# A change to a kernel

A Trainium2 kernel in raw Bass. Each change is traced through the code before it is run; then its result is given, and at the end why.

## The inputs

From the reference program:

~~~python
D_MODEL = 2048
BATCH = 1
SEQ = 256
DEPTH = 2
N_MIXERS = 2
RMS_EPS = 1e-6
LN_EPS = 1e-5
CONV_WIDTH = 31
DA_HEADS = 8
DA_HEAD_DIM = D_MODEL // (2 * DA_HEADS)
DA_V_DIM = 2 * DA_HEAD_DIM
ROPE_THETA = 500000.0
ROT_DIM = DA_HEAD_DIM // 4
Q_BLOCK = 128
D_FF = 5504
FFN_CONV_WIDTH = 3
N_CONF = (DEPTH + 1) // 2
N_ATTN = DEPTH // 2
kernel_name = "hybrid_conformer_diffattn_convffn"
_drawn_inputs = setup_inputs
def setup_inputs(seed: int = 0) -> dict:
    key = jax.random.key(seed)
    ks = jax.random.split(key, 32)
    f32 = jnp.float32
    D, F = D_MODEL, D_FF
    def nrm(k, shape, scale):
        return jax.random.normal(k, shape, f32) * scale
    x = jax.random.normal(ks[0], (BATCH, SEQ, D), f32)
    positions = jnp.broadcast_to(jnp.arange(SEQ, dtype=jnp.int32)[None, :], (BATCH, SEQ))
    return {
        "x": x,
        "positions": positions,
        "norm_mix": 1.0 + nrm(ks[1], (DEPTH, D), 0.01),
        "norm_ffn": 1.0 + nrm(ks[2], (DEPTH, D), 0.01),
        "norm_final": 1.0 + nrm(ks[3], (D,), 0.01),
        "conv_w_in": nrm(ks[4], (N_CONF, D, 2 * D), D ** -0.5),
        "conv_b_in": nrm(ks[5], (N_CONF, 2 * D), 0.01),
        "conv_dw": nrm(ks[6], (N_CONF, CONV_WIDTH, D), CONV_WIDTH ** -0.5),
        "conv_dw_b": nrm(ks[7], (N_CONF, D), 0.01),
        "conv_ln_g": 1.0 + nrm(ks[8], (N_CONF, D), 0.01),
        "conv_ln_b": nrm(ks[9], (N_CONF, D), 0.01),
        "conv_w_out": nrm(ks[10], (N_CONF, D, D), D ** -0.5),
        "conv_b_out": nrm(ks[11], (N_CONF, D), 0.01),
        "attn_w_qkv": nrm(ks[12], (N_ATTN, D, 2 * DA_HEADS * DA_HEAD_DIM * 2 + DA_HEADS * DA_V_DIM), D ** -0.5),
        "attn_lq1": nrm(ks[13], (N_ATTN, DA_HEAD_DIM), 0.1),
        "attn_lk1": nrm(ks[14], (N_ATTN, DA_HEAD_DIM), 0.1),
        "attn_lq2": nrm(ks[15], (N_ATTN, DA_HEAD_DIM), 0.1),
        "attn_lk2": nrm(ks[16], (N_ATTN, DA_HEAD_DIM), 0.1),
        "attn_subln_g": 1.0 + nrm(ks[17], (N_ATTN, DA_V_DIM), 0.01),
        "attn_w_o": nrm(ks[18], (N_ATTN, DA_HEADS * DA_V_DIM, D), (DA_HEADS * DA_V_DIM) ** -0.5),
        "ffn_w_gate": nrm(ks[19], (DEPTH, D, F), D ** -0.5),
        "ffn_w_up": nrm(ks[20], (DEPTH, D, F), D ** -0.5),
        "ffn_dw": nrm(ks[21], (DEPTH, FFN_CONV_WIDTH, F), FFN_CONV_WIDTH ** -0.5),
        "ffn_dw_b": nrm(ks[22], (DEPTH, F), 0.01),
        "ffn_w_down": nrm(ks[23], (DEPTH, F, D), F ** -0.5),
    }
def setup_inputs(seed=0):
    import zlib
    import numpy as np
    out = dict(_drawn_inputs(seed))
    spreads = {}
    factors = {'norm_mix': 5.653,
     'norm_ffn': 6.009,
     'norm_final': 34.613,
     'conv_b_in': 5.719,
     'conv_ln_g': 5.95,
     'conv_ln_b': 5.543,
     'conv_b_out': 9.286,
     'attn_lq1': 64.0,
     'attn_lk1': 51.52,
     'attn_subln_g': 64.0,
     'ffn_dw_b': 8.0,
     'conv_dw_b': 6.0,
     'attn_lq2': 5.556,
     'attn_lk2': 6.058}
    for name, (base, spread) in spreads.items():
        noise = np.random.default_rng([zlib.crc32(name.encode()), seed]).standard_normal(out[name].shape)
        drawn = base * np.exp(spread * noise) if base else spread * noise
        out[name] = __import__('jax').numpy.asarray(drawn.astype(out[name].dtype))
    for name, factor in factors.items():
        out[name] = (out[name] * factor).astype(out[name].dtype)
    return out
~~~

## The kernel

This version passes the check below. Parts that the changes do not touch are left out, as marked.

~~~python
from contextlib import ExitStack
import numpy as np
import concourse.bass as bass
from concourse import mybir
P = 128
F32 = mybir.dt.float32
F32R = mybir.dt.float32r
I32 = mybir.dt.int32
ALU = mybir.AluOpType
ACT = mybir.ActivationFunctionType
AX = mybir.AxisListType
HEADS = 8
# ... lines 13 to 17 left out
STAGES = 4
# ... lines 19 to 31 left out
def transform_rows(taps, block=128):
# ... lines 33 to 49 left out
    for h in range(2):
        part = slice(h * m, (h + 1) * m)
        out[:, h, 0:m] = forward[part, taps - 1:n].T
        out[0:m, 2 + h, :] = inverse[part, taps - 1:n]
        for copy in range(3):
            out[32 * copy + 33 - taps:32 * copy + 32, 4 + h, 0:m] = forward[part, 0:taps - 1].T
        for copy in range(3):
            out[32 * copy:32 * copy + taps, 6 + h, 0:m] = kernel[part, taps - 1 - np.arange(taps)].T
    out[m, 2, :] = 1.0
    return out.astype(np.float32)
class Steps:
    def __init__(self, engine, sem):
        self.engine, self.sem, self.base, self.i, self.per, self.k = engine, sem, 0, 0, 0, 0
# ... lines 63 to 68 left out
    def mark(self, instruction):
        instruction.then_inc(self.sem, 1)
# ... lines 71 to 74 left out
    def wait(self, k=None):
        self.engine.wait_ge(self.sem, self.value(self.k if k is None else k))
def trunk(nc, x_in, positions, norm_mix, norm_ffn, norm_final, conv_w_in, conv_b_in, conv_dw, conv_dw_b,
          conv_ln_g, conv_ln_b, conv_w_out, conv_b_out, attn_w_qkv, attn_lq1, attn_lk1, attn_lq2, attn_lk2,
          attn_subln_g, attn_w_o, ffn_w_gate, ffn_w_up, ffn_dw, ffn_dw_b, ffn_w_down, rope_rows, dft_rows, out):
    _, T, D = x_in.shape
    F = ffn_w_gate.shape[2]
    STACK = conv_dw.shape[0]
    TAPS = STACK // 3 - 1
    FTAPS = ffn_dw.shape[1]
    KD, KF, TB = D // P, F // P, T // P
# ... lines 86 to 90 left out
    assert T == 256 and TB == 2 and KD == 16 and D == HEADS * 2 * P and F % P == 0 and KF % 2 == 1
    WIDE = 4 * P
    KB = BLOCK_TILES // 4
    CH = D // WIDE
    ND = (KF + KB - 1) // KB
    NB = {"conv_in": KD // KB, "conv_out": KD // KB, "down0": ND, "v": KD // KB, "wo": KD // KB, "down1": ND}
    B, C = {}, {}
    blocks = units = 0
    for name, nb, ncks in [("conv_in", 2 * CH * KD // KB, 2 * CH * TB), ("conv_out", CH * KD // KB, CH * TB), ("up0", 2 * KF, 2 * KF),
                           ("down0", CH * ND, CH * TB), ("qk", 2 * KD, 2 * KD), ("v", CH * KD // KB, CH * TB),
                           ("wo", CH * KD // KB, CH * TB), ("up1", 2 * KF, 2 * KF), ("down1", CH * ND, CH * TB)]:
        B[name], C[name] = blocks, units
        blocks, units = blocks + nb, units + ncks
    BLOCKS = blocks
    ORDER = {name: [(c, j) for c in range(2 * CH if name == "conv_in" else CH) for j in range(NB[name])] for name in NB}
    for name in ("conv_out", "wo"):
        early = [(c, j) for j in range(NB[name] - 1) for c in range(2)] if name == "conv_out" else \
            [(c, j) for c in range(2) for j in range(NB[name] - 1)]
        ORDER[name][:2 * NB[name]] = early + [(c, NB[name] - 1) for c in range(2)]
    ENDS = {name: {ORDER[name].index((c, NB[name] - 1)): c for c in range(CH)} for name in NB}
    SHORT = {B[name] + ND * c + ND - 1 for name in ("down0", "down1") for c in range(CH)}
    def depth(n):
        return KF - KB * (ND - 1) if n in SHORT else KB
# ... lines 114 to 120 stand in the diff
    GATE = {"up0": 0, "up1": KF}
    BATCH = 1
    OPER, n = {}, 0
    for name, count in [("x", KD), ("norm", KD // BATCH), ("conv_out", KD), ("up0", KF), ("down0", KD), ("attn", KD),
                        ("wo", KD), ("up1", KF)]:
        OPER[name], n = n, n + count
    OPER["end"] = n
    STAT = {name: n for n, name in enumerate(["input", "conv_out", "down0", "wo", "down1"])}
    with ExitStack() as ctx:
        def sb(name, shape, dt=F32, stack=ctx):
            return stack.enter_context(nc.sbuf_tensor("sb_" + name, shape, dt))
        def sem(name):
            return ctx.enter_context(nc.semaphore(name))
        sb("lead", [P, 224])
        stage = sb("stage", [P, STAGES, BLOCK_TILES * P])
        w_hi = sb("w_hi", [P, PIECES, BLOCK_TILES // 2 * P], F32R)
        w_lo = sb("w_lo", [P, PIECES, BLOCK_TILES // 2 * P], F32R)
        resid = sb("resid", [P, TB, D])
        early_mem = ExitStack()
        bias_rows = sb("bias_rows", [P, D], stack=early_mem)
        gain_rows = sb("gain_rows", [P, D], stack=early_mem)
# ... lines 142 to 178 left out
        in_rows = sb("in_rows", [P, 2, 2, WIDE], stack=conv_mem)
        tap_rows = sb("tap_rows", [P, 2, D], stack=conv_mem)
        dft_hi = sb("dft_hi", [P, 6, P], F32R, stack=conv_mem)
        dft_lo = sb("dft_lo", [P, 6, P], F32R, stack=conv_mem)
        conv = sb("conv", [P, TB, D], stack=conv_mem)
        prev_op = sb("prev_op", [STACK, WIDE], F32R, stack=conv_mem)
        prev_dft = sb("prev_dft", [STACK, 2, P], F32R, stack=conv_mem)
        rows_c = sb("rows_c", [2 * KD + 2, P], stack=conv_mem)
        rows_n = sb("rows_n", [2 * KD, P], stack=conv_mem)
        rows_f = sb("rows_f", [2 * KF, FTAPS + 1, P], stack=conv_mem)
        pos_i = sb("pos_i", [ROT, T], I32, stack=conv_mem)
        turns_2pi = sb("turns_2pi", [ROT, T], stack=conv_mem)
        conv_mem.close()
        start_mem = ExitStack()
        lam_rows = sb("lam_rows", [P, 4, P], stack=start_mem)
        lam_prod = sb("lam_prod", [P, 2, P], stack=start_mem)
        lam_sum = sb("lam_sum", [P, 8], stack=start_mem)
        lam_exp = sb("lam_exp", [P, 8], stack=start_mem)
# ... lines 197 to 203 stand in the diff
        taps_op = sb("taps_op", [STACK, D], F32R, stack=start_mem)
        assert TAPS - 1 <= 32 and STACK == 3 * 32
        start_mem.close()
        attn_mem = ExitStack()
        heads_op = sb("heads_op", [P, KD, 2 * T], F32R, stack=attn_mem)
        probs_t = sb("probs_t", [P, HEADS, 3 * P], stack=attn_mem)
        qk_t = sb("qk_t", [P, 4, T], stack=attn_mem)
        rot = sb("rot", [ROT, 2, T], stack=attn_mem)
        score = sb("score", [P, 2, 3 * P], stack=attn_mem)
        expo = sb("expo", [P, 2, 3 * P], stack=attn_mem)
        probs = sb("probs", [P, 3 * P], stack=attn_mem)
        negl = sb("negl", [P, 3 * P], stack=attn_mem)
        maxes = sb("maxes", [P, 4], stack=attn_mem)
        biases = sb("biases", [P, 4], stack=attn_mem)
        sums = sb("sums", [P, 4], stack=attn_mem)
        recips = sb("recips", [P, 4], stack=attn_mem)
        lam_rec = sb("lam_rec", [P, 2], stack=attn_mem)
        table = sb("table", [P, T], stack=attn_mem)
# ... lines 222 to 231 left out
        tile_landed = [sem(f"tile_landed{q}") for q in range(2)]
        half_landed = sem("half_landed")
        x_first, first_hi, first_lo, rows_done = map(
            sem, ["x_first", "first_hi", "first_lo", "rows_done"])
        landed = [sem(f"landed{s}") for s in range(STAGES)]
        x_loaded = [sem(f"x_loaded{h}") for h in range(X_PARTS)]
        par_d_loaded, par_c_loaded, par_f_loaded, rope_loaded, lam_loaded, stored = map(
            sem, ["par_d_loaded", "par_c_loaded", "par_f_loaded", "rope_loaded", "lam_loaded", "stored"])
        hi_ready, lo_ready, pieces_done = map(sem, ["hi_ready", "lo_ready", "pieces_done"])
        evacuated = sem("evacuated")
        corr_ready = sem("corr_ready")
        gate_ready, gate_acted = sem("gate_ready"), sem("gate_acted")
        value_ready, operand_hi, operand_ready = map(sem, ["value_ready", "operand_hi", "operand_ready"])
        squared, sq_ready, root_ready, diag_row_ready, stat_ready, rms_ready = map(
            sem, ["squared", "sq_ready", "root_ready", "diag_row_ready", "stat_ready", "rms_ready"])
        resid_turned = sem("resid_turned")
        bias_loaded, gain_loaded, gained, const_ready = map(sem, ["bias_loaded", "gain_loaded", "gained", "const_ready"])
        consts_ready = sem("consts_ready")
        par_turned, par_kept = sem("par_turned"), sem("par_kept")
# ... lines 251 to 256 stand in the diff
            sem, ["gate_opened", "glu_ready", "glu_high", "glu_split", "forward_done"])
        prod_ready, prod_high, prod_split, inverse_done, conv_kept = map(
            sem, ["prod_ready", "prod_high", "prod_split", "inverse_done", "conv_kept"])
        ln_ready, ln_rooted, ln_scaled, ln_turned, ln_silu = map(
            sem, ["ln_ready", "ln_rooted", "ln_scaled", "ln_turned", "ln_silu"])
        qk_ready, scored, biased, exped, prob_ready, prob_turned, prob_kept = map(
            sem, ["qk_ready", "scored", "biased", "exped", "prob_ready", "prob_turned", "prob_kept"])
        o_ready, o_squared, o_summed, o_stat, o_root, o_normed = map(
            sem, ["o_ready", "o_squared", "o_summed", "o_stat", "o_root", "o_normed"])
        angle_ready, angle_abs, angle_acted, lam_summed, lam_exped = map(
            sem, ["angle_ready", "angle_abs", "angle_acted", "lam_summed", "lam_exped"])
        row_scaled = [sem(f"row_scaled{b}") for b in range(TB)]
        third_scaled = sem("third_scaled")
        tail_scaled = [sem(f"tail_scaled{b}") for b in range(TB)]
        dve_step, pool_step = sem("dve_step"), sem("pool_step")
        def tiled(w):
            return w.rearrange("(k p) (c n) -> p k c n", p=P, n=P)
        def rows_of(w):
# ... lines 275 to 278 left out
        w_out_r, v_r, w_o_r = rows_of(conv_w_out[0]), rows_of(attn_w_qkv[0][:, 2 * D:3 * D]), rows_of(attn_w_o[0])
# ... lines 280 to 284 left out
        def _(sp):
            def load(i, n, view, k0, tiles, chunk):
                per, first = n
                sp.wait_ge(lo_ready, 2 * per * i + 2 * (first - STAGES) + 2)
                slot = first % STAGES
                sp.dma_start(stage[:, slot, 0:tiles * P].rearrange("p (k n) -> p k n", n=P),
                             view[:, k0:k0 + tiles, chunk, :]).then_inc(landed[slot], 16)
            def wide(name, view, between=None):
                for at, (c, j) in enumerate(ORDER[name]):
                    n = B[name] + at
                    sp.wait_ge(lo_ready, 2 * (n - STAGES) + 2)
                    sp.dma_start(stage[:, n % STAGES, 0:WIDE * depth(n)].rearrange("p (k n) -> p k n", n=WIDE),
                                 view[:, KB * j:KB * j + depth(n), WIDE * c:WIDE * (c + 1)]
                                 ).then_inc(landed[n % STAGES], 16)
# ... lines 299 to 304 left out
            def up(base, layer):
                with sp.Fori(0, KF // 2) as i:
                    up_turn(i, base, layer)
                up_turn(KF // 2, base, layer, 1)
            def conv_in_block(at):
                c, j = ORDER["conv_in"][at]
                first = WIDE * (c // 2) + (0 if c % 2 else D)
                if at >= STAGES:
                    sp.wait_ge(lo_ready, 2 * (at - STAGES) + 2)
                dst = stage[:, at % STAGES, :].rearrange("p (k n) -> p k n", n=WIDE)
                at_half = KB // 2 if at == 0 else 0
                if at_half:
                    sp.dma_start(dst[:, 0, :], w_in_r[:, 0, first:first + WIDE]).then_inc(tile_landed[0], 16)
                    load_x(2 * P, D // X_PARTS).then_inc(x_loaded[0], 16)
                if at == 1:
                    at_half = KB // 2
                    sp.dma_start(dst[:, 0:at_half, :], w_in_r[:, KB * j:KB * j + at_half, first:first + WIDE]
                                 ).then_inc(half_landed, 16)
                sp.dma_start(dst[:, at_half:KB, :], w_in_r[:, KB * j + at_half:KB * (j + 1), first:first + WIDE]
                             ).then_inc(landed[at % STAGES], 16)
            def load_in_rows(c):
                cols = slice(WIDE * c, WIDE * (c + 1))
                for n, v in enumerate((conv_b_in[0:1, D:2 * D], conv_b_in[0:1, 0:D])):
                    sp.dma_start(in_rows[:, c % 2, n, :], v[:, cols].to_broadcast([P, WIDE])
                                 ).then_inc(in_rows_loaded, 16)
            def load_dw_bias(c):
                if c == 0:
                    sp.wait_ge(prod_cleared, 1)
                else:
                    sp.wait_ge(prod_split, 4 * c)
                for b in range(TB):
                    sp.dma_start(prod[HALF:ROWS, 2 * b, :], conv_dw_b[0:1, WIDE * c:WIDE * (c + 1)]
                                 ).then_inc(dw_bias_loaded, 16)
            def load_x(begin, end):
                return sp.dma_start(resid[:, :, begin:end], x_in[0].rearrange("(b p) d -> p b d", p=P)[:, :, begin:end])
            width = D // X_PARTS
            load_x(0, 2 * P).then_inc(x_first, 16)
            conv_in_block(0)
            for h in range(1, X_PARTS):
                load_x(h * width, (h + 1) * width).then_inc(x_loaded[h], 16)
                conv_in_block(h)
            conv_in_block(STAGES)
            sp.dma_start(rope_c[:, :], rope_rows).then_inc(rope_loaded, 16)
# ... lines 348 to 354 stand in the diff
            load_in_rows(1)
            for v, at in ((conv_ln_g, 0), (conv_ln_b, KD), (attn_subln_g, 2 * KD)):
                v = v[0].rearrange("(c p) -> c p", p=P)
                sp.dma_start(rows_c[at:at + v.shape[0], :], v).then_inc(par_c_loaded, 16)
            for n, v in enumerate((attn_lq1, attn_lq2, attn_lk1, attn_lk2)):
                sp.dma_start(lam_rows[:, n, :], v[0:1, :].to_broadcast([P, P])).then_inc(lam_loaded, 16)
            for layer in range(2):
                sp.dma_start(rows_f[layer * KF:(layer + 1) * KF, 0:FTAPS, :],
# ... lines 363 to 370 stand in the diff
                    c = 2 + (at - 19) // 8
                    sp.wait_ge(evacuated, BANKS + 4 * (c - 1))
                    load_in_rows(c)
            load_dw_bias(CH - 1)
            def load_bias():
                sp.wait_ge(pieces_done, 2 * B["conv_out"])
                sp.dma_start(bias_rows[:, :], conv_b_out[0:1, :].to_broadcast([P, D])).then_inc(bias_loaded, 16)
            wide("conv_out", w_out_r, load_bias)
            up(B["up0"], 0)
            wide("down0", down_r[0])
            with sp.Fori(0, HEADS) as i:
                for j in range(4):
                    load(i, (4, B["qk"] + j), w_qkv_v, 0, KD, 2 * i + j % 2 + j // 2 * KD)
            wide("v", v_r)
            wide("wo", w_o_r)
            up(B["up1"], 1)
            def load_gain():
                sp.wait_ge(pieces_done, 2 * B["down1"])
                sp.dma_start(gain_rows[:, :], norm_final.rearrange("(b d) -> b d", b=1).to_broadcast([P, D])
# ... lines 390 to 392 left out
            pieces = ((0, tail_scaled[0], slice(D - WIDE, D)), (0, row_scaled[0], slice(0, D - WIDE)),
                      (1, third_scaled, slice(D - 2 * WIDE, D - WIDE)), (1, row_scaled[1], slice(0, D - 2 * WIDE)),
                      (1, tail_scaled[1], slice(D - WIDE, D)))
            for b, scaled_rows, cols in pieces:
                sp.wait_ge(scaled_rows, 1)
                sp.dma_start(out_v[b][:, cols], resid[:, b, cols]).then_inc(stored, 16)
            sp.wait_ge(stored, 16 * len(pieces))
# ... lines 400 to 439 left out
        def _(act):
            act.dma_start(rows_d[:, :], norm_mix.rearrange("l (c p) -> (l c) p", p=P)).then_inc(par_d_loaded, 16)
            act.dma_start(stage[:, 0, WIDE:2 * WIDE], conv_w_in[0][P:2 * P, D:D + WIDE]).then_inc(tile_landed[1], 16)
            def warm_up(func, at=0):
                nc.scalar.activation(warm[:, at:at + 1], const[:, 0:1], func)
            def hi(i, n, h):
# ... lines 446 to 449 left out
                elif h == 0 or first < 2:
                    act.wait_ge(landed[first % STAGES], 16 * (per // STAGES * i + first // STAGES + 1))
                if 2 * first + h >= PIECES:
                    act.wait_ge(pieces_done, 2 * per * i + 2 * first + h + 1 - PIECES)
                nc.scalar.activation(w_hi[:, (2 * first + h) % PIECES, 0:size],
                                     stage[:, first % STAGES, off:off + size], ACT.Copy).then_inc(hi_ready, 1)
            def hi_tile(q):
                act.wait_ge(tile_landed[q], 16)
                nc.scalar.activation(w_hi[:, 0, WIDE * q:WIDE * (q + 1)], stage[:, 0, WIDE * q:WIDE * (q + 1)],
                                     ACT.Copy).then_inc(hi_ready if q else first_hi, 1)
            def copy_corr(i, base_block, block_n, chunk_n, corr_n):
                act.wait_ge(pieces_done, 2 * 4 * i + 2 * (base_block + block_n) + 2)
                nc.scalar.activation(corr[:, chunk_n % BANKS, :], acc[:, chunk_n % BANKS, T:2 * T],
                                     ACT.Copy).then_inc(corr_ready, 1)
            def operand(i, dst, src, scale, oper):
                nc.scalar.activation(dst, src, ACT.Copy, scale=scale).then_inc(operand_hi, 1)
# ... lines 466 to 471 left out
            def rms_root(n):
                act.wait_ge(sq_ready, n + 1)
                nc.scalar.activation(row_scale[:, n, :], sq_sum[:, n, :], ACT.Sqrt, bias=const[:, 0:1],
                                     scale=1.0 / D).then_inc(root_ready, 1)
            def x_hi(q, part=range(4)):
                for k in [4 * q + f for f in part]:
# ... lines 478 to 489 left out
            def glu_hi(c):
                for b in range(TB):
                    act.wait_ge(glu_ready, TB * c + b + 1)
                    if c:
                        act.wait_ge(forward_done, 4 * (c - 1) + 2 * b + 2)
                    nc.scalar.activation(glu_op[:, b, 0, :], value_t[b], ACT.Copy).then_inc(glu_high, 1)
                act.wait_ge(glu_ready, TB * c + 1)
                for at in (0, 64):
                    nc.scalar.activation(prev_op[at:at + 32, :], value_t[0][P - 32:P, :], ACT.Copy).then_inc(prev_high, 1)
            def prod_hi(c, b):
                if c:
                    if b == 0:
                        act.wait_ge(inverse_done, TB * (c - 1) + 1)
                    else:
                        act.wait_ge(inverse_done, TB * c)
                for m in range(2):
                    act.wait_ge(prod_ready, 4 * c + 2 * b + m + 1)
                    if b == 0 and m == 0:
                        act.wait_ge(dw_bias_loaded, 16 * TB * (c + 1))
                    nc.scalar.activation(prod_op[0:ROWS, b, m, 0, :], prod[0:ROWS, 2 * b + m, :], ACT.Copy).then_inc(prod_high, 1)
            def keep_conv(c, b, banks, at_bank=0):
                act.wait_ge(inverse_done, TB * c + b + 1)
                if (c, b) == (CH - 1, TB - 1):
# ... lines 513 to 522 stand in the diff
                                     aux[0:HALF, n % BANKS, :], ACT.Copy).then_inc(taps_kept, 1)
            act.wait_ge(par_kept, 1)
            act.wait_ge(const_ready, 3)
            warm_up(ACT.Square)
            for q in range(2):
                x_hi(0, [q])
                hi_tile(q)
            hi(0, (0, 0), 1)
            x_hi(0, [2, 3])
            x_hi(1)
            hi(0, (0, 1), 0)
            hi(0, (0, 1), 1)
            for at in range(len(ORDER["conv_in"]) - 1):
                c, j = divmod(at, 8)
                hi(0, (0, at + 2), 0)
                if at in (2, 3):
                    x_squares(2 * (at - 2))
                    x_squares(2 * (at - 2) + 1)
                if at == X_PARTS:
                    taps_hi()
# ... lines 543 to 545 left out
                for n in TAP_TURNS.get(at, ()):
# ... lines 547 to 550 left out
                if at == 7:
                    act.wait_ge(dft_loaded, 16)
                    nc.scalar.activation(dft_hi[:, 0:4, :], dft_in[:, 0:4, :], ACT.Copy).then_inc(dft_high, 1)
                    nc.scalar.activation(prev_dft[:, :, :], dft_in[0:STACK, 4:6, :], ACT.Copy).then_inc(dft_high, 1)
# ... lines 555 to 583 left out
            def norm_quarter(q):
                for k in range(4 * q, 4 * q + 4):
# ... lines 586 to 591 left out
                    nc.scalar.activation(conv_op[:, k, 0:T], corr[:, k % BANKS, :], ACT.Copy).then_inc(operand_hi, 1)
# ... lines 593 to 624 left out
            def up_turn(i, name, layer, first=None, pairs=2):
                for e in range(pairs):
# ... lines 627 to 632 left out
                    elif first is None:
# ... lines 634 to 651 left out
            def exps(i):
                for e in range(2):
                    for b in range(TB):
                        if e == 0 and b == 0:
                            act.wait_ge(biased, i)
                        lo, up_ = (0, P) if b == 0 else (P, 3 * P)
                        nc.scalar.activation(expo[:, e, lo:up_], score[:, e, lo:up_], ACT.Exp,
                                             bias=biases[:, 2 * e + b:2 * e + b + 1], scale=SCALE,
                                             accum_out=sums[:, 2 * e + b:2 * e + b + 1]).then_inc(exped, 1)
            def keep_probs(i):
                act.wait_ge(prob_turned, i)
                nc.scalar.activation(probs_t[:, i - 1, :], aux[:, 2, 0:3 * P], ACT.Copy).then_inc(prob_kept, 1)
# ... lines 664 to 688 left out
            def v_turn(i, first):
                for j in range(4):
# ... lines 691 to 696 left out
                    elif first and j == 3:
                        keep_probs(HEADS)
                    elif j == 0 and not first:
                        squares_of(i - 1, 0)
                        squares_of(i - 1, 1)
                    elif j == 1 and not first:
                        root_of(i - 1, 0)
                        root_of(i - 1, 1)
                    elif j == 2 and not first:
# ... lines 706 to 723 left out
            for b in range(TB):
                act.wait_ge(evacuated, BANKS + C["down1"] + TB * (CH - 1) + b + 1)
                act.wait_ge(squared, TB * (CH * n + CH - 1) + b)
                nc.scalar.activation(square[:, :], resid[:, b, D - WIDE:D], ACT.Square,
                                     accum_out=sq_parts[:, n, b, CH - 1:CH]).then_inc(squared, 1)
                act.wait_ge(sq_ready, n + b + 1)
                nc.scalar.activation(row_scale[:, n, b:b + 1], sq_sum[:, n, b:b + 1], ACT.Sqrt, bias=const[:, 0:1],
                                     scale=1.0 / D).then_inc(root_ready, 1)
                if b == 0:
                    act.wait_ge(rms_ready, len(STAT))
                    act.wait_ge(gained, TB * (CH - 1))
                    rows = resid[:, 0, 0:D - WIDE]
                    nc.scalar.activation(rows, rows, ACT.Copy, scale=row_scale[:, n, 0:1]).then_inc(row_scaled[0], 1)
                else:
                    act.wait_ge(rms_ready, len(STAT) + 1)
                    rows = resid[:, 1, D - 2 * WIDE:D - WIDE]
                    nc.scalar.activation(rows, rows, ACT.Copy, scale=row_scale[:, n, 1:2]).then_inc(third_scaled, 1)
        @block.vector
        def _(dve):
            own = Steps(dve, dve_step)
            def lo(i, n, h):
                per, first = n
                size, off = columns(first)[h], h * columns(first)[0]
                dve.wait_ge(hi_ready, 2 * per * i + 2 * first + h + 1)
                slot = (2 * first + h) % PIECES
                nc.vector.tensor_tensor(w_lo[:, slot, 0:size], stage[:, first % STAGES, off:off + size],
                                        w_hi[:, slot, 0:size].bitcast(F32), ALU.subtract).then_inc(lo_ready, 1)
# ... lines 751 to 780 left out
            def keep(n, dst, src):
                dve.wait_ge(par_turned, n + 1)
                nc.vector.tensor_copy(dst, src).then_inc(par_kept, 1)
            dve.wait_ge(consts_ready, CONSTS)
            keep(0, par_d[:, 0:2 * KD], acc[:, 0, 0:2 * KD])
            dve.wait_ge(par_kept, 1)
# ... lines 787 to 794 left out
            def x_lo(q, part=range(4)):
                for k in [4 * q + f for f in part]:
# ... lines 797 to 841 left out
            def keep_params():
                keep(1, par_c[:, :], aux[:, 1, 0:2 * KD + 2])
                nc.vector.tensor_copy(par_d[:, 2 * KD:4 * KD], aux[:, 1, 2 * T - 2 * KD:2 * T])
                dve.wait_ge(par_turned, 3)
                for k in range(FTAPS + 1):
                    ins = nc.vector.tensor_copy(par_f[:, :, k * KF:(k + 1) * KF],
                                                aux[:, 0, k * 2 * KF:(k + 1) * 2 * KF
                                                    ].rearrange("p (l f) -> p l f", l=2))
                ins.then_inc(par_kept, 1)
                dve.wait_ge(par_kept, 3)
                own.mark(nc.vector.tensor_scalar(subln[:, :], par_c[:, 2 * KD:2 * KD + 2], 1.0 - LAMBDA_INIT, None,
                                                 ALU.mult))
            def measure_conv(c, b):
                if (c, b) == (CH - 1, TB - 1):
                    dve.wait_ge(inverse_done, TB * CH)
                    src = acc[:, TB + b, :]
                else:
                    dve.wait_ge(conv_kept, TB * c + b + 1)
                    src = conv[:, b, WIDE * c:WIDE * (c + 1)]
                nc.vector.bn_stats(ln_sum[:, b, c, :], src).then_inc(conv_measured, 1)
            def taps_lo():
# ... lines 863 to 869 stand in the diff
                nc.vector.tensor_tensor(conv_op[:, k, T:2 * T], corr[:, k % BANKS, :],
                                        conv_op[:, k, 0:T].bitcast(F32), ALU.subtract).then_inc(operand_ready, 1)
            own.turn(0, 1 + 3)
            for q in range(2):
                x_lo(0, [q])
                lo_tile(q)
            lo(0, (0, 0), 1)
            x_lo(0, [2, 3])
            x_lo(1)
            lo(0, (0, 1), 0)
            lo(0, (0, 1), 1)
            for at in range(len(ORDER["conv_in"]) - 1):
                c, j = divmod(at, 8)
                lo(0, (0, at + 2), 0)
                if at == X_PARTS:
                    row_squares(STAT["input"])
                    taps_lo()
                    row_scales(STAT["input"], True)
                if j == 4:
                    keep_gate(c)
                if c > 0 and j == 0:
                    glu(c - 1)
                if c > 0 and j in (3, 4):
                    multiply(c - 1, j - 3)
                    prod_lo(c - 1, j - 3)
# ... lines 895 to 903 stand in the diff
                    nc.vector.memset(prod[:, :, :], 0.0).then_inc(prod_cleared, 1)
                if at == 7:
                    dve.wait_ge(dft_high, 2)
                    nc.vector.tensor_tensor(dft_lo[:, 0:4, :], dft_in[:, 0:4, :], dft_hi[:, 0:4, :].bitcast(F32),
                                            ALU.subtract).then_inc(dft_ready, 1)
                    nc.vector.tensor_tensor(prev_dft[64:STACK, :, :], dft_in[64:STACK, 4:6, :],
                                            prev_dft[64:STACK, :, :].bitcast(F32), ALU.subtract).then_inc(dft_ready, 1)
                if at == 6:
                    dve.wait_ge(lam_loaded, 64)
                    own.mark(nc.vector.tensor_tensor(lam_prod[:, :, :], lam_rows[:, 0:2, :], lam_rows[:, 2:4, :], ALU.mult))
                    own.wait()
                    nc.vector.tensor_reduce(lam_sum[:, 0:2], lam_prod[:, :, :], AX.X, ALU.add).then_inc(lam_summed, 1)
                if at == 7:
                    dve.wait_ge(lam_exped, 1)
                    own.mark(nc.vector.tensor_tensor(lam_neg[:, :], lam_exp[:, 1:2], lam_exp[:, 0:1], ALU.subtract))
                    own.wait()
                    own.mark(nc.vector.tensor_scalar(lam_neg[:, :], lam_neg[:, :], LAMBDA_INIT, None, ALU.subtract))
                if at == 14:
# ... lines 922 to 939 left out
            for q, first, count in ((0, 0, 2), (0, 2, 2), *((q, 4 * q, 4) for q in range(1, CH))):
                for b in range(TB):
                    if first == 0:
                        own.wait(b + 1)
                    elif q == CH - 1:
                        dve.wait_ge(conv_kept, TB * last + b + 1)
# ... lines 946 to 948 left out
                if q == 1:
                    for k in range(2):
                        norm_split(k)
                    lo(0, (0, B["conv_out"] + 1), 0)
                if q == 2:
                    for k in range(2, 4):
                        norm_split(k)
                    lo(0, (0, B["conv_out"] + 1), 1)
# ... lines 957 to 985 left out
            def project(name, gain, bias=False, ahead=2, norm=None):
# ... lines 987 to 989 left out
                for at in range(CH * NB[name]):
# ... lines 991 to 994 left out
                    if ahead <= at + 2 and m + 2 < BLOCKS:
                        lo(0, (0, m + 2), 0)
# ... lines 997 to 1000 left out
                    if ahead <= at + 2 and m + 2 < BLOCKS:
                        lo(0, (0, m + 2), 1)
# ... lines 1003 to 1015 left out
            def up_turn(i, name, layer, first=None, pairs=2):
                for e in range(pairs):
                    n = B[name] + 2 * e
                    f = 2 * i + e
                    lo(i, (4, n + 2), 0)
# ... lines 1021 to 1023 left out
                    lo(i, (4, n + 2), 1)
# ... lines 1025 to 1028 left out
                    elif first is None:
# ... lines 1030 to 1048 left out
                    lo(i, (4, n + 3), 0)
# ... lines 1050 to 1053 left out
                    lo(i, (4, n + 3), 1)
# ... lines 1055 to 1112 left out
            def qk_turn(i, before):
                for j in range(4):
                    lo(i, (4, B["qk"] + j + 2), 0)
                    chunk_sum(summed[:, j % 2, :], i, C["qk"] + j, CORR["qk"] + j)
                    lo(i, (4, B["qk"] + j + 2), 1)
                    if j == 0 and before:
                        maxima(i)
                    elif j == 0:
# ... lines 1121 to 1162 left out
            def v_turn(i, first):
                for j in range(4):
                    lo(0, (0, B["v"] + 4 * i + j + 2), 0)
# ... lines 1166 to 1169 left out
                    lo(0, (0, B["v"] + 4 * i + j + 2), 1)
                    if first and j == 0:
                        maxima(HEADS)
                    elif first and j == 1:
                        combine(HEADS)
                    elif j == 0:
# ... lines 1176 to 1179 left out
                    elif j == 1:
                        o_scale(i - 1, 0)
                    elif j == 2 and not first:
# ... lines 1183 to 1195 left out
            lo(0, (0, B["wo"] + 2), 0)
            o_scale(last, 0)
            lo(0, (0, B["wo"] + 2), 1)
# ... lines 1199 to 1206 left out
            def last_rows(b):
# ... lines 1208 to 1211 left out
                cols = resid[:, b, D - WIDE:D]
# ... lines 1213 to 1219 left out
            def last_tail(b):
                dve.wait_ge(rms_ready, n + b + 1)
                cols = resid[:, b, D - WIDE:D]
                nc.vector.scalar_tensor_tensor(out=cols, in0=cols, scalar=row_scale[:, n, b:b + 1],
                                               in1=gain_rows[:, D - WIDE:D], op0=ALU.mult,
# ... lines 1225 to 1232 left out
            rows = resid[:, 1, 0:D - 2 * WIDE]
# ... lines 1234 to 1236 left out
        def _(pe):
# ... lines 1238 to 1337 left out
                    ins = nc.tensor.matmul(aux[:, 3, T + b * P:T + (b + 1) * P], ones[:, :], diag_row[:, b, :],
                                           start=True, stop=True)
                ins.then_inc(stat_ready, 1)
            def turn_rows(bank, at, src, rows):
                return nc.tensor.transpose(aux[:, bank, at:at + rows], src, ident[0:rows, 0:rows])
            def keep_clock(out, count):
                for _ in range(count):
                    nc.tensor.matmul(out, ones[:, :], ident[:, :], start=True, stop=True)
            pe.wait_ge(consts_ready, 3)
            keep_clock(acc[:, 3, 0:P], 5)
            def turn_x(q, part=range(4)):
                pe.wait_ge(x_first if q == 0 and 0 in part else x_loaded[q], 16)
                for k in [4 * q + f for f in part]:
                    if q:
                        pe.wait_ge(operand_ready, OPER["x"] + k + 1 - BANKS)
                    for b in range(TB):
                        ins = nc.tensor.transpose(aux[:, k % BANKS, b * P:(b + 1) * P], resid[:, b, k * P:(k + 1) * P],
                                                  ident[:, :])
                    ins.then_inc(x_turned, 1)
# ... lines 1357 to 1362 stand in the diff
                nc.tensor.matmul(aux[0:HALF, n % BANKS, :], kern_op[:, n % 2, 0:HALF],
# ... lines 1364 to 1370 stand in the diff
                pe.wait_ge(par_f_loaded, 16 * 4)
                for k in range(FTAPS + 1):
                    ins = turn_rows(0, k * 2 * KF, rows_f[:, k, :], 2 * KF)
                ins.then_inc(par_turned, 1)
            def triple(out, stationary, moving, begin, end):
                (s_hi, s_lo), (m_hi, m_lo) = stationary, moving
                nc.tensor.matmul(out, s_hi, m_hi, start=begin, stop=False)
                nc.tensor.matmul(out, s_hi, m_lo, start=False, stop=False)
                return nc.tensor.matmul(out, s_lo, m_hi, start=False, stop=end)
# ... lines 1380 to 1388 stand in the diff
                        pe.wait_ge(prev_high, 2 * c + 2)
                        pe.wait_ge(prev_split, c + 1)
                    for m in range(2):
                        if b:
                            nc.tensor.matmul(aux[0:HALF, 2 * b + m, :], prev_dft[:, m, 0:HALF], prev_op[:, :],
                                             start=True, stop=False)
                        triple(aux[0:HALF, 2 * b + m, :], (dft_hi[:, m, 0:HALF], dft_lo[:, m, 0:HALF]),
                               (glu_op[:, b, 0, :], glu_op[:, b, 1, :]), b == 0, True).then_inc(forward_done, 1)
            def inverse(c, banks, at_bank=0):
                for b in range(TB):
                    for m in range(2):
                        pe.wait_ge(prod_split, 4 * c + 2 * b + m + 1)
                        ins = triple(banks[:, at_bank + b, :], (dft_hi[0:ROWS, 2 + m, :], dft_lo[0:ROWS, 2 + m, :]),
                                     (prod_op[0:ROWS, b, m, 0, :], prod_op[0:ROWS, b, m, 1, :]), m == 0, m == 1)
                    ins.then_inc(inverse_done, 1)
            pe.wait_ge(par_d_loaded, 16)
            nc.tensor.transpose(acc[:, 0, 0:2 * KD], rows_d[:, :], ident[0:2 * KD, 0:2 * KD]).then_inc(par_turned, 1)
            turn_x(0, [0, 1])
            keep_clock(acc[:, 3, 0:P], 6)
            pe.wait_ge(par_kept, 1)
            def start_x(at, k):
                if at == 0 and k == 1:
                    turn_x(0, [2, 3])
                if at < X_PARTS - 1 and k == 2:
                    turn_x(at + 1)
            for at in range(len(ORDER["conv_in"])):
                c, j = divmod(at, 8)
# ... lines 1416 to 1422 stand in the diff
                elif 0 < c < CH - 1 and j == 5:
                    halfway = lambda: inverse(c - 1, aux)
                if at == len(ORDER["conv_in"]) - 1:
                    rows_first("conv_in", at, [at], normed, KD)
                    break
                wide_block("conv_in", at, normed, KD, [(k, OPER["x"] + k + 1) for k in range(KD)] if at < 4 else (),
                           halfway, start_x)
            pe.wait_ge(evacuated, BANKS + C["conv_out"] - TB)
            forward(CH - 1, [0])
            inverse(CH - 2, acc)
            forward(CH - 1, [1])
            inverse(CH - 1, acc, TB)
            keep_clock(aux[:, 3, 0:P], 9)
            def turn_norm(q):
                if q:
                    pe.wait_ge(ln_scaled, 2 * TB + TB * q)
                for k in range(4 * q, 4 * q + 4):
                    if k in (0, 2):
# ... lines 1441 to 1447 left out
            def next_norm(at, k):
                if at == 1 and k == 0:
                    pe.wait_ge(conv_kept, TB * CH)
                if at % 2 == 1 and at < 2 * CH - 1 and k == 1:
                    turn_norm(at // 2 + 1)
            pe.wait_ge(conv_kept, TB * CH - 1)
# ... lines 1454 to 1484 left out
            def qk_turn(i, before):
                for j in range(4):
# ... lines 1487 to 1491 left out
                    elif j == 1 and not before:
# ... lines 1493 to 1529 left out
            def v_turn(i, first):
                for j in range(4):
# ... lines 1532 to 1539 left out
                    elif j == 1 and not first:
                        o_stats(i - 1, 0)
                        o_stats(i - 1, 1)
                    elif j == 2 and first:
# ... lines 1544 to 1548 left out
            def last_heads(at, k):
# ... lines 1550 to 1552 left out
                elif (at, k) == (1, 0):
                    o_stats(last, 0)
                elif (at, k) == (1, 1):
# ... lines 1556 to 1562 left out
_NAMES = ["x", "positions", "norm_mix", "norm_ffn", "norm_final", "conv_w_in", "conv_b_in", "conv_dw", "conv_dw_b",
          "conv_ln_g", "conv_ln_b", "conv_w_out", "conv_b_out", "attn_w_qkv", "attn_lq1", "attn_lk1", "attn_lq2",
          "attn_lk2", "attn_subln_g", "attn_w_o", "ffn_w_gate", "ffn_w_up", "ffn_dw", "ffn_dw_b", "ffn_w_down"]
def kernel(**inputs):
# ... lines 1567 to 1573 left out
    taps = inputs["conv_dw"][0]
# ... lines 1575 to 1577 left out
    arrays["in_dft_rows"] = transform_rows(inputs["conv_dw"].shape[1])
# ... lines 1579 to 1584 left out
~~~

## The check

Each version is built for the chip and then run in the instruction-level simulator with its race detector on. The run must end, and the outputs must be finite and agree with the reference within bounds. A version can fail by a data race, a semaphore race, a deadlock, NaN or inf, wrong values, a read of memory that it has not written, or a refusal by the build. The simulator fills memory that was never written with NaN and refuses most reads of bytes that still belong to an earlier tile.

## Change 1, to the kernel above

~~~diff
--- before.py
+++ after.py
@@ -114,7 +114,7 @@
     def columns(n):
         return [WIDE * min(KB // 2, depth(n) - h) for h in (0, KB // 2)]
     CONSTS = 6
-    TAP_TURNS = {6: (0, 1), 7: (2, 3, 4), 8: (5, 6, 7)}
+    TAP_TURNS = {7: (0, 1, 2), 8: (3, 4, 5), 9: (6, 7)}
     CORR, n = {}, 0
     for name, count in [("up0", 2 * KF), ("qk", 2 * KD), ("v", 0), ("up1", 2 * KF)]:
         CORR[name], n = n, n + count
@@ -197,7 +197,10 @@
         rows_d = sb("rows_d", [2 * KD, P], stack=start_mem)
         sb("before_prod_op", [P, TB * 2 * WIDE - 7 * P - 16], stack=start_mem)
         dft_in = sb("dft_in", [P, 8, P], stack=start_mem)
-        rows_t = sb("rows_t", [STACK, D], stack=start_mem)
+        rows_t = sb("rows_t", [P, WIDE], stack=start_mem)
+        taps_hi_t = sb("taps_hi", [P, WIDE], F32R, stack=start_mem)
+        taps_lo_t = sb("taps_lo", [P, WIDE], F32R, stack=start_mem)
+        sb("after_taps", [P, D - 3 * WIDE], stack=start_mem)
         kern_op = sb("kern_op", [STACK, 2, P], F32R, stack=start_mem)
         sb("before_conv", [P, 2 * TB * 2 * WIDE + TB * 2 * WIDE + 2 * 2 * WIDE + 2 * D + 2 * 6 * P
                            - 8 * P - D - 2 * P], stack=start_mem)
@@ -251,6 +254,7 @@
         x_turned, in_rows_loaded, dft_loaded, taps_loaded = map(
             sem, ["x_turned", "in_rows_loaded", "dft_loaded", "taps_loaded"])
         dft_high, dft_ready, taps_turned, taps_kept = map(sem, ["dft_high", "dft_ready", "taps_turned", "taps_kept"])
+        taps_stacked = sem("taps_stacked")
         prev_high, prev_split, prod_cleared, taps_high, taps_ready, dw_bias_loaded, conv_measured = map(
             sem, ["prev_high", "prev_split", "prod_cleared", "taps_high", "taps_ready", "dw_bias_loaded", "conv_measured"])
         gate_opened, glu_ready, glu_high, glu_split, forward_done = map(
@@ -348,7 +352,8 @@
             sp.dma_start(pos_i[:, :], positions[0:1, :].to_broadcast([ROT, T])).then_inc(rope_loaded, 16)
             sp.dma_start(rows_n[:, :], norm_ffn.rearrange("l (c p) -> (l c) p", p=P)).then_inc(par_c_loaded, 16)
             sp.dma_start(dft_in[:, :, :], dft_rows).then_inc(dft_loaded, 16)
-            sp.dma_start(rows_t[:, :], conv_dw).then_inc(taps_loaded, 16)
+            for c in range(CH):
+                sp.dma_start(rows_t[32 * c:32 * c + 32, :], conv_dw[0:32, WIDE * c:WIDE * (c + 1)]).then_inc(taps_loaded, 16)
             load_in_rows(0)
             for at in range(STAGES + 1, 2 * STAGES):
                 conv_in_block(at)
@@ -363,8 +368,16 @@
                              ffn_dw[layer].rearrange("k (c p) -> c k p", p=P)).then_inc(par_f_loaded, 16)
                 sp.dma_start(rows_f[layer * KF:(layer + 1) * KF, FTAPS, :],
                              ffn_dw_b[layer].rearrange("(c p) -> c p", p=P)).then_inc(par_f_loaded, 16)
+            def stack_taps():
+                sp.wait_ge(taps_ready, 2)
+                for at, part in ((0, taps_hi_t), (32, taps_lo_t), (64, taps_hi_t)):
+                    for c in range(CH):
+                        sp.dma_start(taps_op[at:at + 32, WIDE * c:WIDE * (c + 1)].bitcast(F32),
+                                     part[32 * c:32 * c + 32, :].bitcast(F32)).then_inc(taps_stacked, 16)
             for at in range(2 * STAGES, len(ORDER["conv_in"])):
                 conv_in_block(at)
+                if at == 2 * STAGES:
+                    stack_taps()
                 if at in (10, 17, 25):
                     load_dw_bias((at - 9) // 8)
                 if at in (19, 27):
@@ -513,10 +526,10 @@
                     act.wait_ge(conv_measured, TB * CH)
                 nc.scalar.activation(conv[:, b, WIDE * c:WIDE * (c + 1)], banks[:, at_bank + b, :], ACT.Copy).then_inc(conv_kept, 1)
             def taps_hi():
-                act.wait_ge(taps_loaded, 16)
+                act.wait_ge(taps_loaded, 16 * CH)
                 act.wait_ge(dft_loaded, 16)
                 nc.scalar.activation(kern_op[:, :, :], dft_in[0:STACK, 6:8, :], ACT.Copy).then_inc(taps_high, 1)
-                nc.scalar.activation(taps_op[:, :], rows_t[:, :], ACT.Copy).then_inc(taps_high, 1)
+                nc.scalar.activation(taps_hi_t[:, :], rows_t[:, :], ACT.Copy).then_inc(taps_high, 1)
             def keep_taps(n):
                 act.wait_ge(taps_turned, n + 1)
                 nc.scalar.activation(tap_rows[0:HALF, n % 2, WIDE * (n // 2):WIDE * (n // 2 + 1)],
@@ -863,7 +876,7 @@
                 dve.wait_ge(taps_high, 2)
                 nc.vector.tensor_tensor(kern_op[64:STACK, :, :], dft_in[64:STACK, 6:8, :],
                                         kern_op[64:STACK, :, :].bitcast(F32), ALU.subtract).then_inc(taps_ready, 1)
-                nc.vector.tensor_tensor(taps_op[32:64, :], rows_t[32:64, :], taps_op[32:64, :].bitcast(F32),
+                nc.vector.tensor_tensor(taps_lo_t[:, :], rows_t[:, :], taps_hi_t[:, :].bitcast(F32),
                                         ALU.subtract).then_inc(taps_ready, 1)
             def norm_split(k):
                 dve.wait_ge(operand_hi, OPER["norm"] + k + 1)
@@ -895,9 +908,9 @@
                 if 0 < c < CH - 1 and j == 6:
                     for b in range(TB):
                         measure_conv(c - 1, b)
-                if at == 8:
+                lo(0, (0, at + 2), 1)
+                if at == 15:
                     keep_params()
-                lo(0, (0, at + 2), 1)
                 if at < 2:
                     x_lo(at + 2)
                 if at == 5:
@@ -1357,6 +1370,7 @@
             def turn_taps(n):
                 if n == 0:
                     pe.wait_ge(taps_ready, 2)
+                    pe.wait_ge(taps_stacked, 16 * 3 * CH)
                     pe.wait_ge(operand_ready, OPER["x"] + KD)
                 if n >= BANKS:
                     pe.wait_ge(taps_kept, n + 1 - BANKS)
@@ -1364,7 +1378,7 @@
                                  taps_op[:, WIDE * (n // 2):WIDE * (n // 2 + 1)], start=True, stop=True
                                  ).then_inc(taps_turned, 1)
             def turn_params():
-                pe.wait_ge(taps_kept, 2 * CH)
+                pe.wait_ge(conv_kept, TB)
                 pe.wait_ge(par_c_loaded, 16 * 4)
                 turn_rows(1, 2 * T - 2 * KD, rows_n[:, :], 2 * KD)
                 turn_rows(1, 0, rows_c[:, :], 2 * KD + 2).then_inc(par_turned, 1)
@@ -1380,9 +1394,10 @@
             def forward(c, rows=range(TB)):
                 if c == 0:
                     pe.wait_ge(dft_ready, 2)
-                    pe.wait_ge(par_kept, 3)
+                    pe.wait_ge(taps_kept, 2 * CH)
                 elif c < CH - 1:
                     pe.wait_ge(conv_kept, TB * c)
+                    pe.wait_ge(par_kept, 3)
                 for b in rows:
                     pe.wait_ge(glu_split, TB * c + b + 1)
                     if b:
@@ -1416,7 +1431,7 @@
                 halfway = None
                 if at in TAP_TURNS:
                     halfway = lambda: [turn_taps(n) for n in TAP_TURNS[at]]
-                elif at == 9:
+                elif at == 15:
                     halfway = turn_params
                 elif c > 0 and j == 2:
                     halfway = lambda: forward(c - 1)
~~~

### Trace

1. The hunks in order.
- `TAP_TURNS` moves to blocks 7, 8, 9 (aux banks, taps_turned, taps_kept).
- `rows_t` becomes [P, WIDE]; `taps_hi_t`, `taps_lo_t` and the filler `after_taps` are added in start_mem.
- Semaphore `taps_stacked` is added.
- The `conv_dw` load becomes four DMAs on taps_loaded.
- `stack_taps` issues twelve SBUF-to-SBUF DMAs into `taps_op` after block 8.
- `taps_hi` waits 16*CH and writes `taps_hi_t`.
- `taps_lo` writes `taps_lo_t`.
- `keep_params` moves from block 8 to block 15, after the second `lo`.
- `turn_taps(0)` also waits taps_stacked.
- `turn_params` waits conv_kept TB instead of taps_kept.
- `forward(0)` waits taps_kept 8; forward(1) and forward(2) add par_kept 3.
- The `turn_params` call moves from block 9 to block 15.

2. Layout. Old `rows_t` took D = 2048 elements per partition. The new four buffers take 3*512 + (2048 - 1536) = 2048. `kern_op` and `taps_op` keep their offsets. Counting from the start of start_mem: 2048 before `dft_in`, `dft_in` at 2048, `rows_t` at 3072, `taps_hi_t` at 3584, `taps_lo_t` at 4096, filler at 4608, `kern_op` at 5120, `taps_op` at 2048 + 13824 = 15872. The names and the sums put 2048..6144 under `prod_op` and 15872 under `conv[:, 0, :]`. No space grows.

3. Is every byte of the new buffers written first? c = 0..3 fills rows 0:32, 32:64, 64:96, 96:128 with `conv_dw[0:32, 512c:512c+512]`, so all 128 partitions are covered. Four DMAs give 64, and `act.wait_ge(taps_loaded, 16 * CH)` waits for 64, the full count. ACT then writes all of `taps_hi_t`. DVE waits taps_high 2 and subtracts into `taps_lo_t`, with both inputs starting at partition 0. This closes.

4. Does the stack have the old content? Old `taps_op` held hi in rows 0:32, lo in 32:64 and hi in 64:96. The loop `((0, taps_hi_t), (32, taps_lo_t), (64, taps_hi_t))` writes the same order, chunk c going from partitions 32c to columns 512c. Old rows came from three separate groups of the 96-row input, new ones all from the first group. The host lines that build the stack are left out. `transform_rows` fills its three kernel copies identically in rows 0..30 of each group and leaves row 31 at zero, which matches three equal tap copies. `STACK == 3 * 32` and TAPS = 31 hold. The products remain hi*hi, hi*lo and lo*hi.

5. Are the DMAs legal? Both sides are `.bitcast(F32)`, so dtypes agree; the Trainium skill's DMA page lets only GpSimd cast, and says that a float32r destination always casts. Here there is no cast on SP. The innermost run is 512 contiguous elements and dim 0 alone carries partitions. The rounded bits were made by ACT and DVE writes to F32R tiles and are copied unchanged. Whether a builder check demands that a float32r matmul operand be written directly as F32R is something the Trainium skill does not say. This stays as a residual risk.

6. Are the stacking DMAs ordered with their source and reader? `sp.wait_ge(taps_ready, 2)` follows both DVE subtractions, which follow both ACT copies. The twelve DMAs add 16 each, 192, and PE waits `16 * 3 * CH` = 192. Only the full total is awaited, so early engine completions of one DMA cannot stand in for another. `kern_op` is covered by the kept taps_ready 2.

7. Can SP's new wait close a cycle? Before it, SP has issued blocks 0..8; block 8 needs lo_ready 2*4+2 = 10, reached when block 4 is split in DVE trip at=2. taps_ready 2 comes in trip at=4, after `lo` of block 6. Block 6, `rows_t` and `dft_in` were issued earlier. PE's first dependence on the stack is halfway through block 7. ACT and DVE reach trip 4 with pieces of blocks no later than 6, which need no stack. Block 9 is issued afterwards. No cycle.

8. Tap turns by hand. Block 7 uses n=0,1,2 in aux banks 0,1,2. Block 8 uses n=3,4,5: n=4 needs taps_kept 1 and n=5 needs 2. Block 9 uses n=6,7, needing 3 and 4. ACT's loop goes by `TAP_TURNS.get(at, ())`, so keep 0..2 falls in trip 7 and keep 3..5 in trip 8. The exact keep lines are left out. The old sequence had the same dependence, and n=0 still waits for all 16 x operands before reusing aux.

9. Are the overlays safe? `prod_hi(0, 0)` writes over `rows_t`, `taps_hi_t`, `taps_lo_t` and `kern_op`. It waits prod_ready; the product needs forward(0), which waits `taps_kept, 2 * CH`. That follows every tap matmul, and those waited for all twelve DMAs. The DMA reads are therefore finished. `keep_conv(0, 0)` overwrites `taps_op` only after inverse_done, and PE matmuls complete in program order per the Trainium skill's TensorE page. This closes.

10. `forward(0)` in block 10 writes aux 0..3. Its new taps_kept 8 says that ACT has read all tap banks. The dropped par_kept 3 guarded parameter bytes, which are no longer in aux then. Keeps 6 and 7 belong to ACT trip 9, with nothing printed there that waits for forward(0).

11. `turn_params` in block 15. inverse(0) in block 13 puts results in aux 0 and 1; ACT reads them into `conv` and raises conv_kept to 2. The new wait TB = 2 covers both reads. Banks 0 and 1 held forward results too, but inverse waited prod_split for the products. Transposes write bank 1 columns 0..33 and 480..511 and bank 0 columns 0..343. DVE copies bank 1 after par_turned 2 and bank 0 after 3, so writer and reader never share an active bank.

12. What writes aux next? forward(1) in block 18 waits par_kept 3 and conv_kept 2. par_kept 3 sits on the last bank-0 copy, after the bank-1 copies on in-order DVE. forward(2) has the same wait. forward(3) follows in PE order. No bank conflict.

13. Can trip 15 deadlock? DVE splits both halves of block 17 ahead of `keep_params()`. ACT's second half of block 17 waits for an older piece, and PE block 15 already has its operands. The halfway wait conv_kept 2 is met by trip 14 as seen by DVE, whose `measure_conv(0, b)` at j == 6 waits conv_kept 1 and 2. PE then raises par_turned 2 and 3 and DVE continues. No cycle is visible.

14. Does moving subln's `own.mark` upset the step counts? `own.turn(0, 1 + 3)` matches lam_prod, two lam_neg marks and subln. Subln was fourth and is still fourth, if the left-out body at `at == 14` neither marks nor turns. That body is unseen; the printed total of four leaves no room for a mark there. The `lam_prod` and `lam_neg` waits use counts 1 and 2, unaffected.

15. Are parameters read early? `par_d[:, 0:2 * KD]` is kept at par_kept 1 for x. Printed lines show no use of `par_c`, `par_f` or the other half of `par_d` between blocks 8 and 15. Layer norm comes after conv_in. The row buffers lie past `conv` in conv_mem, outside every start_mem overlay.

16. Weighing: no certain fault follows from the printed lines. The riskiest new access is the DMA read of `taps_hi_t` and `taps_lo_t` under the later `prod_op`, closed by `pe.wait_ge(taps_stacked, 16 * 3 * CH)` and taps_kept 8 before forward(0). What remains is a possible builder objection to DMA-written float32r operands and the unseen block at 14. The forecast is a pass.

Verdict before the run: it passes the check (chance of passing: 77 in 100).

### Result

The version passed the check. It also gave the right result on a Trainium2 chip.

## Why change 1 passed

A near version deadlocked:

~~~text
DeadlockException: Deadlock detected!
simulate(): machine quiescent with 18 timeline(s) still parked — deadlock:
  core 0 I-10558: parked on SemWait { wait: SyncWait { sync_type: semaphore, id: 96, ant_name: Some("barrier_Pool_Activation_PE_DVE_SP_gather"), wait_mode: sem_ge_imm, wait_value: Some(4), wait_reg: None }, receive_overhead_ns: 8 }
  core 0 I-123: parked on SemWait { wait: SyncWait { sync_type: semaphore, id: 122, ant_name: Some("lo_ready"), wait_mode: sem_ge_imm, wait_value: Some(22), wait_reg: None }, receive_overhead_ns: 0 }
[cut]
~~~

From that version to this one:

~~~diff
--- before.py
+++ after.py
@@ -909,7 +909,7 @@
                     for b in range(TB):
                         measure_conv(c - 1, b)
-                if at == 8:
+                lo(0, (0, at + 2), 1)
+                if at == 15:
                     keep_params()
-                lo(0, (0, at + 2), 1)
                 if at < 2:
                     x_lo(at + 2)
@@ -1379,5 +1379,5 @@
                                  ).then_inc(taps_turned, 1)
             def turn_params():
-                pe.wait_ge(taps_kept, 2 * CH)
+                pe.wait_ge(conv_kept, TB)
                 pe.wait_ge(par_c_loaded, 16 * 4)
                 turn_rows(1, 2 * T - 2 * KD, rows_n[:, :], 2 * KD)
@@ -1395,7 +1395,8 @@
                 if c == 0:
                     pe.wait_ge(dft_ready, 2)
-                    pe.wait_ge(par_kept, 3)
+                    pe.wait_ge(taps_kept, 2 * CH)
                 elif c < CH - 1:
                     pe.wait_ge(conv_kept, TB * c)
+                    pe.wait_ge(par_kept, 3)
                 for b in rows:
                     pe.wait_ge(glu_split, TB * c + b + 1)
@@ -1431,5 +1432,5 @@
                 if at in TAP_TURNS:
                     halfway = lambda: [turn_taps(n) for n in TAP_TURNS[at]]
-                elif at == 9:
+                elif at == 15:
                     halfway = turn_params
                 elif c > 0 and j == 2:
~~~

The easiest break is a `turn_params` that is never called. PE picks one branch per block: `if at in TAP_TURNS:` comes first. With `TAP_TURNS = {7: ..., 8: ..., 9: (6, 7)}`, block 9 always takes it. In the near version `elif at == 9:` is therefore dead code: `par_turned` stays at 1.

DVE in trip 8 does `lo(0, (0, 10), 0)`, bringing `lo_ready` to 21, then enters `keep_params()`, where `keep(1, ...)` waits for `par_turned` 2. The second `lo` of block 10 stands behind it, so 22 never comes. The message shows I-123 parked on `lo_ready` >= 22; likely this is SP before block 14, since 2 * (14 - 4) + 2 = 22. The barrier wait is a consequence.

`elif at == 15:` keeps this version right: 15 is not a key of `TAP_TURNS`, so PE issues the transposes and raises `par_turned` to 2 and 3. `keep_params()` moves to trip 15, behind both `lo` calls. `forward(0)` in block 10 must then not ask for `par_kept` 3, which comes later; it waits `taps_kept, 2 * CH`, and `forward(1)` in block 18 takes the `par_kept` wait. The rule comes from the code: a wait needs an increment that is really issued, before anything that depends on the wait.

The trace in hindsight. The forecast was right. Step 13 decided it: DVE splits block 17 ahead of `keep_params()`, and `conv_kept` 2 comes by trip 14, so PE can raise `par_turned`. One step is false in a detail: step 9 says that `prod_hi(0, 0)` writes over all four tap buffers, but `prod_op[0:ROWS, b, m, 0, :]` with b = 0 covers only two slices of WIDE. By step 2's offsets these are 2048..2560 and 3072..3584, so of the four it reaches only `rows_t`; `taps_hi_t` falls to the low part for b = 0, and `taps_lo_t` and `kern_op` to `prod_hi(0, 1)`. These writes also come after `forward(0)`, so the step's conclusion stands. The gap is that no step tests whether the branch for block 9, or for 15, is reachable beside the new `TAP_TURNS` keys, and step 16 ranks the stacking DMAs as riskiest instead. Steps 8 and 10 place the keeps by a left-out body; step 14 rests on the unseen block at 14; step 4 on the left-out host stack. The pass settles step 5's doubt about the builder and DMA-written float32r operands only for these SBUF-to-SBUF copies into `taps_op`. The chip run, separately reported, gave the right result. Steps 2, 6, 7 and 11 recount correctly: offset 15872, 192, 10, and columns 0..343.

To carry over. When a change adds a key to a table tested by the first branch of an `if`/`elif` chain, check that no later branch for the same index is shadowed, and that every wait on the work it called still has an issued increment. When that work moves later, check each earlier wait on its result.
